# A change to a kernel

A Trainium2 kernel in raw Bass. Each change is traced through the code before it is run; then its result is given, and at the end why.

## The inputs

From the reference program:

~~~python
D_MODEL = 1024
BATCH = 1
SEQ = 256
DEPTH = 2
N_MIXERS = 2
N_CONV_LAYERS = (DEPTH + 1) // 2
N_POOL_LAYERS = DEPTH // 2
CONV_WIDTH = 3
POOL_WINDOWS = (2, 4, 8, 16)
N_POOL_GROUPS = len(POOL_WINDOWS)
POOL_GROUP_W = D_MODEL // N_POOL_GROUPS
N_KEYS = 128
N_EXPERTS = N_KEYS * N_KEYS
PEER_HEADS = 8
PEER_TOPK = 16
D_QUERY = 256
D_HALF = D_QUERY // 2
TOK_CHUNK = 128
N_MOD = 6
EPS = 1e-6
kernel_name = "hybrid_shortconv_pool_peer_adaln"
_drawn_inputs = setup_inputs
def setup_inputs(seed: int = 0) -> dict:
    key = jax.random.key(seed)
    ks = jax.random.split(key, 20)
    D = D_MODEL
    nrm = lambda k, shape, s: jax.random.normal(k, shape, jnp.float32) * s
    inv = D ** -0.5
    return {
        "x": nrm(ks[0], (BATCH, SEQ, D), 1.0),
        "c": nrm(ks[1], (BATCH, D), 1.0),
        "norm1_g": 1.0 + nrm(ks[2], (DEPTH, D), 0.05),
        "norm2_g": 1.0 + nrm(ks[3], (DEPTH, D), 0.05),
        "w_mod": nrm(ks[4], (DEPTH, D, N_MOD * D), 0.5 * inv),
        "b_mod": nrm(ks[5], (DEPTH, N_MOD * D), 0.02),
        "conv_w_in": nrm(ks[6], (N_CONV_LAYERS, D, 3 * D), inv),
        "conv_w": nrm(ks[7], (N_CONV_LAYERS, CONV_WIDTH, D), CONV_WIDTH ** -0.5),
        "conv_w_out": nrm(ks[8], (N_CONV_LAYERS, D, D), inv),
        "pool_w_in": nrm(ks[9], (N_POOL_LAYERS, D, D), inv),
        "pool_w_grp": nrm(ks[10], (N_POOL_LAYERS, N_POOL_GROUPS, POOL_GROUP_W, POOL_GROUP_W), POOL_GROUP_W ** -0.5),
        "pool_scale": 1.0 + nrm(ks[11], (N_POOL_LAYERS, D), 0.1),
        "pool_w_out": nrm(ks[12], (N_POOL_LAYERS, D, D), inv),
        "peer_w_q": nrm(ks[13], (DEPTH, D, PEER_HEADS * D_QUERY), inv),
        "peer_k1": nrm(ks[14], (DEPTH, N_KEYS, D_HALF), D_HALF ** -0.5),
        "peer_k2": nrm(ks[15], (DEPTH, N_KEYS, D_HALF), D_HALF ** -0.5),
        "peer_u": nrm(ks[16], (DEPTH, N_EXPERTS, D), inv),
        "peer_v": nrm(ks[17], (DEPTH, N_EXPERTS, D), 0.5),
        "final_g": 1.0 + nrm(ks[18], (D,), 0.05),
    }
def setup_inputs(seed=0):
    import zlib
    import numpy as np
    out = dict(_drawn_inputs(seed))
    spreads = {}
    factors = {}
    for name, (base, spread) in spreads.items():
        noise = np.random.default_rng([zlib.crc32(name.encode()), seed]).standard_normal(out[name].shape)
        drawn = base * np.exp(spread * noise) if base else spread * noise
        out[name] = __import__('jax').numpy.asarray(drawn.astype(out[name].dtype))
    for name, factor in factors.items():
        out[name] = (out[name] * factor).astype(out[name].dtype)
    return out
~~~

## The kernel

This version passes the check below. Parts that the changes do not touch are left out, as marked.

~~~python
from contextlib import ExitStack
import concourse.bass as bass
from concourse import mybir
F32 = mybir.dt.float32
F32R = mybir.dt.float32r
BF16 = mybir.dt.bfloat16
U32 = mybir.dt.uint32
ALU = mybir.AluOpType
ACT = mybir.ActivationFunctionType
AX_X = mybir.AxisListType.X
P = 128
D = 1024
DC = D // P
T = 256
TC = T // P
LAYERS = 2
NEXT = 5
MODS = 6
HEADS = 8
KEYS = 128
TOPK = 16
HALF = KEYS // 2
EPS = 1e-6
RING = 4
AHEAD = 3
WINDOWS = (16, 8, 4, 2)
PAD = max(WINDOWS)
TAPS = 3
SET = 8
SETS = P // SET
PAIRS = SET // 2
LATE_T = 64
LATE_UP = 108
LATE_SETS = LATE_T // SET
LAYER_SETS = 2 * SETS - LATE_SETS
WAYS = 4
LATE_S = LATE_T * WAYS // P
LATE_K = TOPK // WAYS
LATE_GROUPS = HALF // 2
TURN = 76
FIRST_SET = 80
BANKS = 4
FOLDS = BANKS + KEYS - FIRST_SET
PARTS = 3
CHUNK = 1024
CHUNKS = KEYS * P // CHUNK
WRING = 4
WTILES = 2
GROUPS = KEYS // WTILES
LOWEST = -3.0e38
C_C, C_N1, C_N2 = 0, 8, 24
C_BM = 40
C_CW = C_BM + LAYERS * MODS * DC
C_PS = C_CW + TAPS * DC
C_FG = C_PS + DC
C_IOTA = C_FG + DC
C_EYE = C_IOTA + P
C_CNT = C_EYE + P
SMALL = C_CNT + len(WINDOWS) * PAD
HEAD = [(1, 0, 1), (1, 1, 1), (1, 2, 2), (1, 4, 2), (1, 6, 2), (0, 0, 2), (0, 2, 2), (0, 4, 2), (0, 6, 1), (0, 7, 1)]
STREAM = [[("conv_in", 24), ("conv_out", 8), ("query", 16), ("up", KEYS), ("down", KEYS)],
          [("pool_in", 8), ("pool_group", 4), ("pool_out", 8), ("query", 16), ("up", KEYS), ("down", KEYS)]]
def places():
    at, n = {}, 0
    for layer, runs in enumerate(STREAM):
        for name, tiles in runs:
            at[layer, name] = n
            n += tiles
    return at, n
class Steps:
    def __init__(self, eng, sem):
        self.eng, self.sem, self.n = eng, sem, 0
    def did(self, ins):
        ins.then_inc(self.sem, 1)
        self.n += 1
        return self.n
    def need(self, value):
        self.eng.wait_ge(self.sem, value)
    def link(self, ins):
        self.need(self.did(ins))
def program(nc, small, x_in, k_t, w_mod, conv_in, conv_out, query, up, down, pool_in, pool_group, pool_out,
            x_spill, out):
    AT, TILES = places()
    tiles_of = {("conv_in", 0): conv_in, ("conv_out", 0): conv_out, ("pool_in", 1): pool_in,
                ("pool_group", 1): pool_group, ("pool_out", 1): pool_out}
    for layer in range(LAYERS):
        for name, src in (("query", query), ("up", up), ("down", down)):
            tiles_of[name, layer] = src[layer]
    with ExitStack() as ctx:
        def sb(name, shape, dt):
            return ctx.enter_context(nc.sbuf_tensor(name, shape, dt))
        def sem(name):
            return ctx.enter_context(nc.semaphore(name))
        A = sb("acts", [P, KEYS * T], F32)
        raw = sb("raw", [P, RING, D], F32)
        high = [sb(f"high{s}", [P, DC, P], F32R) for s in range(RING)]
        low = [sb(f"low{s}", [P, DC, P], F32R) for s in range(RING)]
        mov = sb("mov", [P, DC, 2, T], F32R)
        mov_h, mov_l = mov[:, :, 0], mov[:, :, 1]
        sm = sb("sm", [P, SMALL], F32)
        mod = sb("mod", [P, MODS * DC], F32)
        gs = sb("gs", [P, DC], F32)
        cact = sb("cact", [P, DC], F32)
        ctmp = sb("ctmp", [P, DC], F32)
        ones = sb("ones", [P, P], F32)
        eps = sb("eps", [P, 1], F32)
        warm = sb("warm", [P, 1], F32)
        zeros = sb("zeros", [P, P], BF16)
        same32 = sb("same32", [P, P], F32)
        added = sb("added", [P, T], F32)
        GT0, DEST = added[:, 0:P], added[:, P:T].bitcast(U32)
        tok = sb("tok", [P, 1], F32)
        idx1 = sb("idx1", [P, P], BF16)
        idx2 = sb("idx2", [P, P], BF16)
        gate = sb("gate", [P, P // 2, PARTS, 2], BF16)
        wt = [added[:]] + [mov_h[:, RING + n].bitcast(F32) for n in range(WRING - 1)]
        table = [nc.dram_tensor(f"table{n}", (P * KEYS * P, 1), F32, kind="Internal").ap() for n in range(LAYERS)]
        rows = [v.rearrange("(p n) one -> p (n one)", p=P) for v in table]
        table2 = [nc.dram_tensor(f"late{n}", (P * KEYS * LATE_T, 1), F32, kind="Internal").ap() for n in range(LAYERS)]
        rows2 = [v.rearrange("(p n) one -> p (n one)", p=P) for v in table2]
        shelf = [nc.dram_tensor(f"shelf{n}", (LATE_S, P, 2 * P // WAYS), F32, kind="Internal").ap() for n in range(LAYERS)]
        wt2 = [mov_l[:, RING + n, 0:WTILES * LATE_T].bitcast(F32) for n in range(WRING)]
        hot1 = sb("hot1", [P, 2, PAIRS, PARTS, HALF, 2], BF16)
        hot2 = sb("hot2", [P, 2, PAIRS, P, 2], BF16)
        gate_rest = hot2[:].rearrange("p a b c d -> p (a b c d)").bitcast(F32)[:, 0:P]
        LN = P // WAYS
        spare = [gate[:, 0:LATE_T // 2].rearrange("p h n two -> p (h n two)").bitcast(F32)[:, 0:2 * LN],
                 idx1[:, 0:LATE_T].bitcast(F32), idx2[:, 0:LATE_T].bitcast(F32)]
        LATE_AT = [spare[0][:, 0:LN].bitcast(U32), spare[1].bitcast(U32)]
        LATE_GATE = [spare[0][:, LN:2 * LN], spare[2]]
        iota = sm[:, C_IOTA:C_IOTA + KEYS].bitcast(BF16).rearrange("p (n two) -> p n two", two=2)
        eye = sm[:, C_EYE:C_EYE + P]
        def part(a, n):
            return A[:, a:a + n]
        X = part(0, DC * T).rearrange("p (c t) -> p c t", c=DC)
        mtile = part(2048, 2 * D).rearrange("p (s n) -> p s n", s=2)
        ntile = part(10240, NEXT * D).rearrange("p (s n) -> p s n", s=NEXT)
        macc = part(4096, MODS * D).rearrange("p (m n) -> p m n", m=MODS)
        keys = part(15360, 2 * P).rearrange("p (s n) -> p s n", s=2)
        msum = part(16064, MODS * D // 32).rearrange("p (m n) -> p m n", m=MODS)
        B0 = HALF * T
        mhead = part(B0, 2 * DC * D).rearrange("p (m k n) -> p m k n", m=2, k=DC)
        xr = part(13312, DC * T).rearrange("p (c t) -> p c t", c=DC)
        SQ0 = 11264
        sq = part(SQ0, DC * T).rearrange("p (c t) -> p c t", c=DC)
        sd = part(10240, TC)
        rstd = part(10240 + TC, TC)
        total = part(10240 + 3 * T, T)
        diag = part(10240 + 2 * TC, T).rearrange("p (c t) -> p c t", c=TC)
        vp = part(B0, 2 * (T + 2)).rearrange("p (s t) -> p s t", s=2)
        cs = part(B0 + 1024, 2 * T).rearrange("p (s t) -> p s t", s=2)
        cv = part(B0 + 1536, 3 * T).rearrange("p (s t) -> p s t", s=3)
        Z = part(B0 + 2560, DC * T).rearrange("p (c t) -> p c t", c=DC)
        UP = part(B0 + 4864, DC * (PAD + T)).rearrange("p (c t) -> p c t", c=DC)
        W1 = part(B0 + 7168, 2 * (PAD + T)).rearrange("p (c t) -> p c t", c=2)
        W2 = part(B0 + 7936, 2 * (PAD + T)).rearrange("p (c t) -> p c t", c=2)
        WS = part(B0 + 8704, 2 * PAD).rearrange("p (c t) -> p c t", c=2)
        ROWS = TC * HEADS
        E = part(B0, TC * D).rearrange("p (tc n) -> p tc n", tc=TC)
        B1 = TURN * T
        Q = part(B1, 2 * HEADS * T).rearrange("p (n t) -> p n t", n=2 * HEADS)
        S = part(B1 + 4096, ROWS * 2 * KEYS)
        EQ = part(B1 + 8192, 2 * 2 * TOPK * TOPK)
        o = B1 + 9216
        SC = part(o, T)
        FL = part(o + 256, T).bitcast(U32)
        IDX = part(o + 512, 2 * T).bitcast(U32)
        LPLACE = part(o, P)
        PACK = part(o + 256, 2 * P).rearrange("p (q a n) -> p q a n", q=WAYS, a=2)
        AB = part(o + 1024, 4 * TOPK).bitcast(U32)
        EX = part(o + 1088, 2 * T)
        GT1 = part(o + 1600, P)
        PLACE = part(o + 1600 + P, TOPK)
        SUM = part(o + 1856, ROWS)
        RS = part(o + 1872, ROWS)
        twice = part(15616, KEYS).bitcast(BF16).rearrange("p (n two) -> p n two", two=2)
        nothing = hot2[:].rearrange("p a b c d -> p (a b c d)").bitcast(F32)
        own = part(15616 + KEYS, P)
        v16 = part(o + 1888, 4 * TOPK).rearrange("p (r s n) -> p r s n", r=2, s=2)
        s3 = part(o + 1952, 4 * KEYS).rearrange("p (r s n) -> p r s n", r=2, s=2)
        cand = part(o + 2464, 2 * TOPK * TOPK).rearrange("p (r n) -> p r n", r=2)
        cand2 = part(o + 2976, 2 * TOPK * TOPK).rearrange("p (r n) -> p r n", r=2)
        def psum(name, n):
            return ctx.enter_context(nc.psum_tensor(name, [P, n, 512], F32))
# ... lines 185 to 189 left out
        low_ready = sem("low_ready")
# ... lines 191 to 219 left out
        picked, landed, weighed = sem("picked"), sem("landed"), sem("weighed")
        zeroed = [sem(f"zeroed{n}") for n in range(LAYERS)]
        wt_in = [sem(f"wt_in{n}") for n in range(WRING)]
        packed, shelved, fetched = sem("packed"), sem("shelved"), sem("fetched")
        zeroed2 = [sem(f"zeroed2_{n}") for n in range(LAYERS)]
        late_in = [sem(f"late_in{n}") for n in range(LATE_S)]
        wt2_in = [sem(f"wt2_in{n}") for n in range(WRING)]
        weighed2 = sem("weighed2")
# ... lines 228 to 240 left out
        GROUP = range(AT[1, "pool_group"], AT[1, "pool_group"] + 4)
        def tile_row(s):
            return raw[:, s]
        def taken_of(n, v):
            return v[:, 0:D // 2] if isinstance(n, int) and n in GROUP else v
        def flat(t):
            return t[:].rearrange("p a b -> p (a b)")
        def side(m):
            return acc[:, m % 4] if m % 4 < 2 else ps[:, m % 4 - 2]
        def turned_back(c):
            b = (ps, acc)[c // 4]
            return b[:, c % 4 // 2, (c % 2) * T:(c % 2 + 1) * T]
        block = ctx.enter_context(nc.Block())
        @block.sync
        def _(sp):
# ... lines 256 to 258 left out
            def load(layer, name, j, s):
                n0 = AT[layer, name]
                static = isinstance(j, int)
                if not static or n0 + j >= RING:
                    sp.wait_ge(low_ready, j + (n0 - RING + 1))
                src = tiles_of[name, layer]
                src = src[j] if static else src[bass.ds(j, 1)].rearrange("a p n -> (a p) n")
                sp.dma_start(tile_row(s), src).then_inc(raw_full[s], 16)
            def load_mod(layer, m, k, t, slot):
                sp.wait_ge(mtile_used, t + 1)
                sp.dma_start(mtile[:, slot], w_mod[layer, k * P:(k + 1) * P, m * D:(m + 1) * D]
                             ).then_inc(mtile_in[slot], 16)
# ... lines 271 to 286 left out
                for u in range(2 * DC):
                    if behind[u] == t:
                        load_mod(0, *mods[u], u, u % 2)
                if t in shift2:
                    n = shift2[t]
                    sp.wait_ge(macc_done, 1)
                    if n >= 2:
                        sp.wait_ge(shift2_in[n % 2], (n // 2) * 16)
                    sp.dma_start(mhead[:, 1, n], w_mod[0, n * P:(n + 1) * P, 3 * D:4 * D]
                                 ).then_inc(shift2_in[n % 2], 16)
            def run(layer, name, tiles, first=0):
                with sp.Fori(0, tiles // RING) as i:
                    for s in range(RING):
                        load(layer, name, i * RING + (first + s), s)
            def clear(layer, at):
                cols = bass.ds(at, CHUNK) if not isinstance(at, int) else slice(at, at + CHUNK)
                sp.dma_start(rows[layer][:, cols], nothing).then_inc(zeroed[layer], 16)
            def clear_late(layer, n):
                at = HALF * LATE_T + n * CHUNK
                sp.dma_start(rows2[layer][:, at:at + CHUNK], nothing).then_inc(zeroed2[layer], 16)
            sp.wait_ge(const_ready, 5)
            for layer in range(LAYERS):
                if layer == 1:
                    run(1, "pool_in", 8)
                    for q in range(4):
                        sp.wait_ge(low_ready, GROUP[q] - RING + 1)
                        sp.dma_start(raw[:, q, 0:D // 2], pool_group[q][:, 0:D // 2]).then_inc(raw_full[q], 16)
                    run(1, "pool_out", 8)
                for j in range(16):
                    load(layer, "query", j, j % RING)
                    if j % 2:
                        k = j // 2
                        if layer == 0:
                            sp.wait_ge(shift2_used, k + 1)
                        else:
                            sp.wait_ge(z_ready, DC)
                        sp.dma_start(mhead[:, 1, k], w_mod[layer, k * P:(k + 1) * P, 5 * D:6 * D]
                                     ).then_inc(gate2_in[k], 16)
                    elif layer == 0:
                        clear(0, j // 2 * CHUNK)
                if layer == 0:
                    for j in range(8):
                        load(0, "up", j, j % RING)
                        clear(0, (8 + j) * CHUNK)
                    with sp.Fori(0, CHUNKS // 2) as i:
                        for s in range(RING):
                            load(0, "up", i * RING + (8 + s), s)
                            if s % 2:
                                clear(1, i * (2 * CHUNK) + s // 2 * CHUNK)
                    done = 8 + CHUNKS // 2 * RING
                    for n in range(LAYERS * LATE_T * HALF // CHUNK):
                        load(0, "up", done + n, n % RING)
                        clear_late(n % LAYERS, n // LAYERS)
                    done += LAYERS * LATE_T * HALF // CHUNK
                else:
                    done = 0
                run(layer, "up", LATE_UP - done, done)
                sp.wait_ge(shelved, 16 * LATE_S * (layer + 1))
                sp.wait_ge(hot1_ready, layer * LAYER_SETS + LATE_SETS)
                sp.dma_start(spare[0], shelf[layer][0]).then_inc(fetched, 16)
                for n in (1, 2):
                    sp.dma_start(spare[n], shelf[layer][1][:, (n - 1) * LN:n * LN]).then_inc(fetched, 16)
                run(layer, "up", KEYS - LATE_UP, LATE_UP)
                def fetch(i, s, free):
                    if free is not None:
                        sp.wait_ge(weighed, free)
                    n = WTILES * P
                    at = i * (WRING * n) + s * n
                    cols = bass.ds(at, n) if not isinstance(at, int) else slice(at, at + n)
                    sp.dma_start(wt[s], rows[layer][:, cols]).then_inc(wt_in[s], 16)
                for j in range(2 * RING):
                    load(layer, "down", j, j % RING)
                    if j == 0:
                        sp.wait_ge(landed, 16 * TOPK * HEADS * (layer + 1))
                    elif j == RING - 1:
                        sp.wait_ge(product, AT[layer, "down"] + RING)
                    for q in ({0: (0,), RING - 1: (1, 2, 3)}.get(j, ())):
                        fetch(0, q, layer * GROUPS - WRING + q + 1 if layer else None)
                with sp.Fori(0, (HALF - 2 * RING) // RING) as i:
                    for s in range(RING):
                        load(layer, "down", i * RING + (2 * RING + s), s)
                        fetch(i + 1, s, i * WRING + (layer * GROUPS + s + 1))
                for q in range(RING):
                    load(layer, "down", HALF + q, q)
                    fetch(GROUPS // WRING - 1, q, (layer + 1) * GROUPS - 2 * WRING + q + 1)
                sp.wait_ge(wl_ready, (2 * layer + 1) * HALF)
                sp.wait_ge(spilled, 16 * (layer + 1))
                sp.dma_start(A[:, 0:DC * T], x_spill).then_inc(reloaded, 16)
                if layer == 1:
                    run(1, "down", HALF - RING, HALF + RING)
                else:
                    sp.dma_start(keys, k_t[1]).then_inc(keys_in, 16)
                    for j in range(HALF):
                        if j >= RING:
                            load(0, "down", HALF + j, j % RING)
                        if j % 8 < NEXT:
                            t = j // 8 * NEXT + j % 8
                            m, k = t // DC, t % DC
                            sp.wait_ge(next_used, t + 1)
                            sp.dma_start(ntile[:, j % 8], w_mod[1, k * P:(k + 1) * P, m * D:(m + 1) * D]
                                         ).then_inc(next_in[j % 8], 16)
            for n in range(4):
                sp.wait_ge(xr_done, 4 * DC + 2 * n + 2)
                sp.dma_start(out[:, 2 * n * T:(2 * n + 2) * T],
                             A[:, B0 + 2 * n * T:B0 + (2 * n + 2) * T]).then_inc(stored, 16)
            sp.wait_ge(stored, 4 * 16)
        @block.gpsimd
        def _(pool):
            nc.gpsimd.memset(ones[:], 1.0).then_inc(const_ready, 1)
            nc.gpsimd.memset(eps[:], EPS).then_inc(const_ready, 1)
            nc.gpsimd.memset(zeros[:], 0.0).then_inc(const_ready, 1)
            nc.gpsimd.memset(macc[:, 2:MODS].rearrange("p m n -> p (m n)"), 0.0).then_inc(const_ready, 1)
            nc.gpsimd.memset(nothing, 0.0).then_inc(const_ready, 1)
            def add_gates(layer, p):
                pool.wait_ge(picked, layer * HEADS + p + 1)
                if layer or p:
                    pool.wait_ge(landed, 16 * TOPK * (layer * HEADS + p))
                for k in range(TOPK):
                    col = p * TOPK + k
                    nc.gpsimd.indirect_dma_start(
                        table[layer], bass.IndirectOffsetOnAxis(ap=DEST[:, col:col + 1], axis=0),
                        GT0[:, col:col + 1], None,
                        compute_op=ALU.add).then_inc(landed, 16)
            def add_late(layer, n, k):
                h, m = n // LATE_S, n % LATE_S
                if k == 0 and (layer or h):
                    pool.wait_ge(late_in[m], 16 * LATE_K * (layer * HEADS + h))
                col = h * LATE_K + k
                nc.gpsimd.indirect_dma_start(
                    table2[layer], bass.IndirectOffsetOnAxis(ap=LATE_AT[m][:, col:col + 1], axis=0),
                    LATE_GATE[m][:, col:col + 1], None,
                    compute_op=ALU.add).then_inc(late_in[m], 16)
            def fetch_late(layer, i, s, free):
                if free is not None:
                    pool.wait_ge(weighed2, free)
                n = WTILES * LATE_T
                at = i * (WRING * n) + (HALF * LATE_T + s * n)
                cols = bass.ds(at, n) if not isinstance(at, int) else slice(at, at + n)
                nc.gpsimd.dma_start(wt2[s], rows2[layer][:, cols]).then_inc(wt2_in[s], 16)
            for layer in range(LAYERS):
                pool.wait_ge(zeroed[layer], 16 * CHUNKS)
                for p in range(HEADS):
                    add_gates(layer, p)
                pool.wait_ge(landed, 16 * TOPK * HEADS * (layer + 1))
                pool.wait_ge(zeroed2[layer], 16 * (LATE_T * HALF // CHUNK))
                pool.wait_ge(fetched, 16 * 3 * (layer + 1))
                for n in range(LATE_S * HEADS):
                    for k in range(LATE_K):
                        add_late(layer, n, k)
                pool.wait_ge(product, AT[layer, "down"] + RING)
                for n in range(LATE_S):
                    pool.wait_ge(late_in[n], 16 * LATE_K * HEADS * (layer + 1))
                for s in range(WRING):
                    fetch_late(layer, 0, s, layer * LATE_GROUPS - WRING + s + 1 if layer else None)
                with pool.Fori(0, LATE_GROUPS // WRING - 1) as i:
                    for s in range(WRING):
                        fetch_late(layer, i + 1, s, i * WRING + (layer * LATE_GROUPS + s + 1))
        @block.scalar
        def _(act):
            act.sem_inc(evac_act, 2)
            act.sem_inc(evac_dve, 2)
            def round_tile(n, s):
                act.wait_ge(product, n + 1)
                nc.scalar.activation(taken_of(n, flat(high[s])), taken_of(n, tile_row(s)), ACT.Copy
                                     ).then_inc(high_ready, 1)
            def arrived(k, s):
                act.wait_ge(raw_full[s], k * 16)
            def ahead(i, n0, s):
                t = s + AHEAD
                arrived(i + (n0 // RING + t // RING + 1), t % RING)
                round_tile(i * RING + (n0 + t), t % RING)
            def second_half(i, n, bank_, to):
                act.wait_ge(product, i * RING + (n + 1 + RING))
                nc.scalar.activation(to, bank_[:, T:2 * T], ACT.Copy).then_inc(half_out, 1)
            def load_table(func):
                warm_count[0] += 1
                nc.scalar.activation(warm[:], eps[:], func).then_inc(warmed, 1)
                act.wait_ge(warmed, warm_count[0])
            warm_count = [0]
            def square(c):
                nc.scalar.activation(sq[:, c], X[:, c], ACT.Square).then_inc(sq_done, 1)
            def norm(k):
                if k == 0:
                    act.wait_ge(x_in_s, 16)
                    for c in range(DC):
                        square(c)
                elif k % 2:
                    act.dma_start(x_spill, flat2(X)).then_inc(spilled, 16)
                act.wait_ge(stat_done, k + 1)
                nc.scalar.activation(sd, gp[:, 0, 0:TC], ACT.Sqrt, bias=eps[:, 0:1],
                                     scale=1.0 / D).then_inc(sd_done, 1)
                if k == 4:
                    return
                if k == 0:
                    for n in range(AHEAD):
                        arrived(1, n)
# ... lines 483 to 489 left out
            def flat2(v):
                return v.rearrange("p c t -> p (c t)")
            def split_z(free, ready):
                for c in range(DC):
                    act.wait_ge(*free(c))
                    act.wait_ge(*ready(c))
                    nc.scalar.activation(mov_h[:, c], Z[:, c], ACT.Copy).then_inc(mh_done, 1)
            def only_round(n0, tiles):
                with act.Fori(0, tiles // RING) as i:
                    for s in range(RING):
                        ahead(i, n0, s)
            def conv_in_rounds(n0):
                for t in range(3 * DC - 1):
                    ahead(t // RING, n0, t % RING)
                    if t % 3 == 0:
                        act.wait_ge(evac_dve, 2 + t)
                        act.wait_ge(product, n0 + t + 1 + RING)
                        nc.scalar.activation(cs[:, t // 3 % 2], ps[:, t % 2, 0:T], ACT.Copy).then_inc(evac_dve, 1)
                split_z(lambda c: (freed, c + 1), lambda c: (evac_dve, 2 + 3 * (c + 1)))
                ahead((3 * DC - 1) // RING, n0, (3 * DC - 1) % RING)
            def round_and_square(n0, evac0):
                for c in range(DC + 1):
                    if c < DC:
                        ahead(c // RING, n0, c % RING)
                    if c:
                        act.wait_ge(evac_dve, 2 + evac0 + c)
                        nc.scalar.activation(sq[:, c - 1], X[:, c - 1], ACT.Square).then_inc(sq_done, 1)
# ... lines 517 to 520 left out
            load_table(ACT.Sqrt)
            for layer in range(LAYERS):
                norm_k = 2 * layer
                norm(norm_k)
# ... lines 525 to 561 left out
                def gelu(i, first, s):
                    ahead(i, n0 + first, s)
                    act.wait_ge(product, i * RING + (n0 + first + s + 1 + RING))
                    nc.scalar.activation(A[:, bass.ds(i * (RING * T) + (first + s) * T, T)],
                                         ps[:, s % 2, 0:T], ACT.Gelu).then_inc(evac_act, 1)
                def gelus(first, trips):
                    with act.Fori(0, trips) as i:
                        for s in range(RING):
                            gelu(i, first, s)
# ... lines 571 to 588 left out
                def place(i, s):
                    return A[:, bass.ds(i * (RING * T) + (FIRST_SET + s) * T, T)]
                def gelu_sum(i, s):
                    act.wait_ge(folded, i * RING + (k0 + s + 1))
                    nc.scalar.activation(place(i, s), place(i, s), ACT.Gelu).then_inc(evac_act, 1)
# ... lines 594 to 596 left out
                act.wait_ge(packed, layer + 1)
                for n in range(LATE_S):
                    t = LATE_T // LATE_S
                    act.dma_start(shelf[layer][n].rearrange("(q t) n -> t q n", q=WAYS),
                                  PACK[n * t:(n + 1) * t].rearrange("p q a n -> p q (a n)")).then_inc(shelved, 16)
                trips = (KEYS - FIRST_SET) // RING - 2
# ... lines 603 to 607 left out
                def last_gelu(j):
                    act.wait_ge(folded, k0 + j - FIRST_SET + 1)
                    h = A[:, j * T:(j + 1) * T]
                    nc.scalar.activation(h, h, ACT.Gelu).then_inc(evac_act, 1)
                def weight(g, s, group, late=None):
                    act.wait_ge(weighed, group + (layer * GROUPS + 1))
                    if late is not None:
                        act.wait_ge(weighed2, late + (layer * LATE_GROUPS + 1))
                    nc.scalar.activation(mov_h[:, s], A[:, bass.ds(g * T, T)] if not isinstance(g, int)
                                         else A[:, g * T:(g + 1) * T], ACT.Copy).then_inc(wh_ready, 1)
# ... lines 618 to 655 left out
                def evac(b):
                    act.wait_ge(acc_done, 3 * layer + b + 1)
                    nc.scalar.activation(E[:, b % 2, (b // 2) * 512:(b // 2 + 1) * 512], acc[:, b, :], ACT.Copy
                                         ).then_inc(acc_out_act, 1)
                def squares(c0):
                    for c in range(c0, c0 + DC // 2):
                        act.wait_ge(x_ready, layer * DC + c + 1)
                        square(c)
# ... lines 664 to 674 left out
        def _(dve):
            steps = Steps(dve, step)
            did, need, link = steps.did, steps.need, steps.link
            def turn(v, n):
                return v.rearrange("p (r n) -> p r n", n=n)
            def rest_of(n):
                if n < TILES:
                    dve.wait_ge(high_ready, n + 1)
                    w = taken_of(n, flat(high[n % RING])).bitcast(F32)
                    nc.vector.tensor_tensor(taken_of(n, flat(low[n % RING])), taken_of(n, tile_row(n % RING)),
                                            w, ALU.subtract).then_inc(low_ready, 1)
            def slot(n):
                rest_of(n + AHEAD)
# ... lines 688 to 698 left out
            def add_mod(m, tile, k, first):
                c = cact[:, k:k + 1]
                if first:
                    return nc.vector.tensor_scalar(macc[:, m], tile, c, None, ALU.mult)
                return nc.vector.scalar_tensor_tensor(macc[:, m], tile, c, macc[:, m], ALU.mult, ALU.add)
            def head_mod(m):
                for n, (block_, k0, ks) in enumerate(HEAD):
                    if block_ == m:
                        dve.wait_ge(mhead_in[n], 16)
                        for k in range(k0, k0 + ks):
                            link(add_mod(m, mhead[:, m, k], k, k == 0))
                dve.sem_inc(macc_done, 1)
# ... lines 711 to 726 left out
            def quarters(m):
                nc.vector.tensor_reduce(msum[:, m], macc[:, m].rearrange("p (j i) -> p j i", i=32), AX_X, ALU.add,
                                        apply_transpose=True).then_inc(quarters_done, 1)
# ... lines 730 to 755 left out
                def scaled(c):
                    dst = xr[:, c] if k < 4 else A[:, B0 + c * T:B0 + (c + 1) * T]
                    nc.vector.scalar_tensor_tensor(dst, X[:, c], weight[:, c:c + 1], gp[:, 0, T:2 * T], ALU.mult,
                                                   ALU.mult).then_inc(xr_done, 1)
                def rest(c):
                    moved[0] += 1
                    dve.wait_ge(mh_done, moved[0])
                    nc.vector.scalar_tensor_tensor(mov_l[:, c], xr[:, c], shift[:, c:c + 1],
                                                   mov_h[:, c].bitcast(F32), ALU.add,
                                                   ALU.subtract).then_inc(ml_done, 1)
# ... lines 766 to 780 left out
            def split_z(c0=0, c1=DC):
                for c in range(c0, c1):
                    moved[0] += 1
                    dve.wait_ge(mh_done, moved[0])
                    nc.vector.tensor_tensor(mov_l[:, c], Z[:, c], mov_h[:, c].bitcast(F32),
                                            ALU.subtract).then_inc(ml_done, 1)
            def bank(n0, j):
                slot(n0 + j)
                dve.wait_ge(product, n0 + j + 1 + RING)
                return ps[:, j % 2, 0:T]
            def use_mtile(m, k, t, slot_):
                dve.wait_ge(mtile_in[slot_], t)
                add_mod(m, mtile[:, slot_], k, False).then_inc(mtile_used, 1)
            def shift2(c):
                dve.wait_ge(shift2_in[c % 2], (c // 2 + 1) * 16)
                if c:
                    dve.wait_ge(shift2_used, c)
                add_mod(3, mhead[:, 1, c], c, c == 0).then_inc(shift2_used, 1)
            def residual(n0, layer):
                t0 = layer * (DC - 2)
                def add_squares(c):
                    if c >= 2:
                        dve.wait_ge(total_done, t0 + c - 1)
                    dve.wait_ge(sq_done, (2 * layer + 1) * DC + c + 1)
                    nc.vector.tensor_tensor(total, sq[:, 0] if c == 1 else total, sq[:, c],
                                            ALU.add).then_inc(total_done, 1)
# ... lines 807 to 828 left out
            def retrieval(layer, n0):
                tile = [0]
                def beside():
                    slot(n0 + tile[0])
                    tile[0] += 1
                def four(p):
                    return [(r, side, S[:, (2 * p + r) * 2 * KEYS + side * KEYS:][:, 0:KEYS])
                            for r in range(2) for side in range(2)]
                def index(p, r, side):
                    a = ((2 * p + r) * 2 + side) * TOPK
                    return IDX[:, a:a + TOPK]
                def best(p, r):
                    a = (2 * p + r) * TOPK
                    return SC[:, a:a + TOPK], FL[:, a:a + TOPK]
                def numbers(p):
                    cols = slice(2 * p * TOPK, 2 * (p + 1) * TOPK)
                    two = SC[:, cols].rearrange("p (r k) -> p r k", r=2)
                    top, total_ = RS[:, 2 * p:2 * p + 2], SUM[:, 2 * p:2 * p + 2]
                    n = 2 * TOPK
# ... lines 848 to 865 left out
                    dve.wait_ge(soft_exp, HEADS * layer + p + 1)
                    summed = did(nc.vector.tensor_reduce(total_, two, AX_X, ALU.add))
                    yield
                    need(summed)
# ... lines 870 to 883 left out
                    for r, to in ((0, GT0), (1, GT1)):
                        nc.vector.tensor_tensor(to[:, one], two[:, r], top[:, r:r + 1].broadcast_to([P, TOPK]),
                                                ALU.mult)
                    need(placed)
# ... lines 888 to 972 left out
                if layer == 0:
                    for n in range(LAYERS):
                        dve.wait_ge(zeroed[n], 16 * CHUNKS)
                        dve.wait_ge(zeroed2[n], 16 * (LATE_T * HALF // CHUNK))
                nc.vector.tensor_copy(idx1[:], gp[:, 0, 0:P]).then_inc(turned_out, 1)
                nc.vector.tensor_copy(idx2[:], gp[:, 0, P:2 * P]).then_inc(turned_out, 1)
                full = gp[:, 1, 0:P].rearrange("p (h two) -> p h two", two=2)
                rest = gate_rest.rearrange("p (h two) -> p h two", two=2)
                link(nc.vector.tensor_copy(gate[:, :, 0], full))
                nc.vector.tensor_tensor(rest, full, gate[:, :, 0], ALU.subtract).then_inc(turned_out, 1)
                dve.wait_ge(turned_out, 3 * (layer + 1))
                link(nc.vector.tensor_copy(gate[:, :, 1], rest))
                link(nc.vector.tensor_tensor(rest, rest, gate[:, :, 1], ALU.subtract))
                link(nc.vector.tensor_copy(gate[:, :, 2], rest))
            def pack():
                t = slice(0, LATE_T)
                def ways(v):
                    return v[t].rearrange("p (h q k) -> p h q k", h=HEADS, q=WAYS)
                def to(a):
                    return PACK[t, :, a].rearrange("p q (h k) -> p h q k", h=HEADS)
                link(nc.vector.scalar_tensor_tensor(LPLACE[t], EX[t, T + P:2 * T], float(KEYS), EX[t, P:T],
                                                    ALU.mult, ALU.add))
                nc.vector.tensor_copy(to(1), ways(GT1))
                done = did(nc.vector.tensor_scalar(to(0).bitcast(U32), ways(LPLACE), float(LATE_T), tok[t, 0:1],
                                                   ALU.mult, ALU.add))
                need(done)
                dve.sem_inc(packed, 1)
            def hots(half, k):
                u = k % 2
                def over(v, n):
                    v = v[:, k * SET:(k + 1) * SET].rearrange("p (h two) -> p h two", two=2)
                    return v.unsqueeze(2).broadcast_to([P, PAIRS, n, 2])
                def number(a, b):
                    return iota[:, a:b].unsqueeze(1).broadcast_to([P, PAIRS, b - a, 2])
                eq = hot1[:, u, :, PARTS - 1]
                same = did(nc.vector.tensor_tensor(eq, number(half * HALF, (half + 1) * HALF), over(idx1, HALF),
                                                   ALU.is_equal))
                nc.vector.tensor_tensor(hot2[:, u], number(0, P), over(idx2, P), ALU.is_equal)
                need(same)
                parts = gate[:, k * PAIRS:(k + 1) * PAIRS].rearrange("p h n two -> p (h n) two")
                nc.vector.tensor_tensor(
                    hot1[:, u].rearrange("p h n e two -> p (h n) e two"),
                    eq.unsqueeze(2).broadcast_to([P, PAIRS, PARTS, HALF, 2]).rearrange("p h n e two -> p h n (e two)"),
                    parts.unsqueeze(2).broadcast_to([P, PAIRS * PARTS, HALF, 2]), ALU.mult).then_inc(hot1_ready, 1)
            def weigh(layer, half, k):
                u = k % 2
                dve.wait_ge(scattered, layer * LAYER_SETS + half * (SETS - LATE_SETS) + k + 1)
                a = A[:, half * B0:half * B0 + HALF * T].rearrange("p (g t) -> p g t", t=T)
                a = a[:, :, P + k * SET:P + (k + 1) * SET]
                g = gp[:, u, :].rearrange("p (t g) -> p g t", t=SET)
                nc.vector.tensor_tensor(a, a, g, ALU.mult).then_inc(weighted, 1)
            def weigh_first(layer, q):
                dve.wait_ge(wt_in[q % WRING], 16 * (layer * (GROUPS // WRING) + q // WRING + 1))
                a = A[:, WTILES * q * T:WTILES * (q + 1) * T].rearrange("p (g t) -> p g t", t=T)[:, :, 0:P]
                nc.vector.tensor_tensor(a, a, wt[q % WRING].rearrange("p (g t) -> p g t", t=P),
                                        ALU.mult).then_inc(weighed, 1)
            def weigh_late(layer, q):
                dve.wait_ge(wt2_in[q % WRING], 16 * (layer * (LATE_GROUPS // WRING) + q // WRING + 1))
                g0 = HALF + WTILES * q
                a = A[:, g0 * T:(g0 + WTILES) * T].rearrange("p (g t) -> p g t", t=T)[:, :, P:P + LATE_T]
                nc.vector.tensor_tensor(a, a, wt2[q % WRING].rearrange("p (g t) -> p g t", t=LATE_T),
                                        ALU.mult).then_inc(weighed2, 1)
            halves = [0]
            def fold(bank_, at):
                halves[0] += 1
                dve.wait_ge(half_out, halves[0])
                return nc.vector.tensor_tensor(A[:, at:at + T], bank_[:, 0:T], A[:, at:at + T], ALU.add)
            def two_sets(half, k):
                for n in range(2):
                    weigh(layer, half, k + n)
                for n in range(2, 4):
                    if k + n < SETS:
                        hots(half, k + n)
            for layer in range(LAYERS):
                if layer == 0:
                    norm(0, lambda: finish_mod(0, 0, 1))
# ... lines 1049 to 1088 left out
                else:
# ... lines 1090 to 1092 left out
                    def window(g, w):
                        dve.wait_ge(evac_dve, 2 + 32 + 2 * g + 2)
                        src, span, spare = UP[:, 2 * g:2 * g + 2], 1, [W1, W2]
                        end = PAD + T
                        while span < w:
                            dst = spare[0]
                            lo = 2 * span - 1
                            link(nc.vector.tensor_tensor(dst[:, :, lo:end], src[:, :, lo:end],
                                                         src[:, :, lo - span:end - span], ALU.add))
                            src, span, spare = dst, 2 * span, spare[::-1]
                        u = UP[:, 2 * g:2 * g + 2]
                        z = Z[:, 2 * g:2 * g + 2]
# ... lines 1105 to 1148 left out
                def low_weight(g):
                    if g < KEYS:
                        s = g % RING
                        dve.wait_ge(wh_ready, g + (layer * KEYS + 1))
                        nc.vector.tensor_tensor(mov_l[:, s], A[:, g * T:(g + 1) * T], mov_h[:, s].bitcast(F32),
                                                ALU.subtract).then_inc(wl_ready, 1)
# ... lines 1155 to 1161 left out
                for j in range(FIRST_SET, KEYS):
# ... lines 1163 to 1166 left out
                    if j == FIRST_SET + 16:
                        dve.wait_ge(shelved, 16 * LATE_S * (layer + 1))
                    slot(n0 + j)
                    fold(side(j - FIRST_SET), j * T).then_inc(folded, 1)
# ... lines 1171 to 1221 left out
                def evac(b):
                    nc.vector.tensor_copy(E[:, b % 2, (b // 2) * 512:(b // 2 + 1) * 512], acc[:, b, :]
                                          ).then_inc(acc_out_dve, 1)
                def add_to_x(c0):
                    for c in range(c0, c0 + DC // 2):
                        if c % 2 == 0:
                            dve.wait_ge(back, (layer * DC + c) // 2 + 1)
                        nc.vector.scalar_tensor_tensor(X[:, c], turned_back(c),
                                                       mod[:, 5 * DC + c:5 * DC + c + 1], X[:, c],
                                                       ALU.mult, ALU.add).then_inc(x_ready, 1)
# ... lines 1232 to 1250 left out
        def _(pe):
# ... lines 1252 to 1254 left out
            def mod_products(m, c0=0, c1=DC):
                for c in range(c0, c1):
                    ins = nc.tensor.matmul(gp[:, 1, m * DC + c:m * DC + c + 1], macc[:, m, c * P:(c + 1) * P],
                                           ones[:, 0:1], start=True, stop=True)
                return ins
            def sum_mod(m):
                if sums[0]:
                    pe.wait_ge(mod_taken, 4 * sums[0])
                sums[0] += 1
                mod_products(m).then_inc(msum_done, 1)
            quartered = [0]
            def add_quarters(m0, m1):
                pe.wait_ge(mod_taken, 4 * sums[0])
                sums[0] += 1
                quartered[0] += m1 - m0
                pe.wait_ge(quarters_done, quartered[0])
                n = D // 32
                nc.tensor.matmul(gp[:, 1, m0 * n:m1 * n], same32[:],
                                 msum[:, m0:m1].rearrange("p m n -> p (m n)"),
                                 start=True, stop=True).then_inc(msum_done, 1)
            def keep_warm(n):
                for _ in range(n):
                    nc.tensor.matmul(acc[:, 3, 0:P], zeros[:], zeros[:], start=True, stop=True)
            def token_sums(src, first, last):
                for tc in range(TC):
                    ins = nc.tensor.matmul(gp[:, 0, tc:tc + 1], src[:, tc * P:(tc + 1) * P], ones[:, 0:1],
                                           start=(first and tc == 0), stop=last, skip_group_check=True)
                if last:
                    ins.then_inc(stat_done, 1)
            def square_sums(k, c0, c1):
                for c in range(c0, c1):
                    pe.wait_ge(sq_done, DC * k + c + 1)
                    token_sums(sq[:, c], c == 0, c == DC - 1)
            def total_sums(k):
                pe.wait_ge(total_done, (k // 2 + 1) * (DC - 2))
                token_sums(total, True, False)
                square_sums(k, DC - 1, DC)
            def spread(k):
                for tc in range(TC):
                    pe.wait_ge(diag_done, TC * k + tc + 1)
                    ins = nc.tensor.matmul(gp[:, 0, T + tc * P:T + (tc + 1) * P], ones[:], diag[:, tc],
                                           start=True, stop=True)
                ins.then_inc(spread_done, 1)
            moved = [0]
            def moving(c):
                pe.wait_ge(ml_done, moved[0] * DC + c + 1)
# ... lines 1301 to 1304 left out
                def one(s, w, m, c, first, last):
                    return nc.tensor.matmul(ps[:, s, 0:T], w[s][:, c], m[:, c], start=first, stop=last)
# ... lines 1307 to 1326 left out
            def three(dst, s, c, mv, first, last, skip=False):
                for n, (w, m) in enumerate(((high, mov_h), (high, mov_l), (low, mov_h))):
                    ins = nc.tensor.matmul(dst, w[s][:, c], m[:, mv], start=(first and n == 0),
                                           stop=(last and n == 2), skip_group_check=skip)
                return ins
# ... lines 1332 to 1364 left out
            def run(layer, name, tiles, evac, evac0, behind_norm=False):
                if behind_norm:
                    first_two(layer, name, evac, evac0)
                for s in range(2 if behind_norm else 0, RING):
                    project(layer, name, 0, s, evac, evac0)
                n = tiles // RING - 2
                if n:
                    with pe.Fori(0, n) as i:
                        for s in range(RING):
                            project(layer, name, i, RING + s, evac, evac0)
                for s in range(tiles - RING, tiles):
                    project(layer, name, 0, s, evac, evac0, name == "conv_in" and s == tiles - 1)
                if name != "query":
                    moved[0] += 1
            for layer in range(LAYERS):
                out_act = layer * (16 + KEYS)
                if layer == 0:
# ... lines 1382 to 1422 left out
                def up_tile(i, first, s, per=RING):
                    pe.wait_ge(low_ready, i * per + (n0 + first + s + 1))
                    pe.wait_ge(evac_act, i * per + (out_act + 16 + first + s + 1))
                    for c in range(DC):
                        ins = three(ps[:, s % 2, 0:T], s % RING, c, c, c == 0, c == DC - 1)
                    ins.then_inc(product, 1)
# ... lines 1429 to 1441 left out
                def scatter(half, i, k, per=0):
                    k0 = layer * LAYER_SETS + half * SETS
                    u = k % 2
                    pe.wait_ge(hot1_ready, i * per + (k0 + k + 1))
                    for j in range(SET):
                        for n in range(PARTS):
                            ins = nc.tensor.matmul(gp[:, u, j * HALF:(j + 1) * HALF], hot2[:, u, j // 2, :, j % 2],
                                                   hot1[:, u, j // 2, n, :, j % 2], start=(n == 0),
                                                   stop=(n == PARTS - 1))
                    ins.then_inc(scattered, 1)
# ... lines 1452 to 1468 left out
                def late_tile(i, s, freeing=False):
                    pe.wait_ge(low_ready, i * 12 + (n0 + FIRST_SET + s + 1))
                    pe.wait_ge(folded, i * 12 + (layer * FOLDS + s + 1))
                    side_by_side(side(s), s % RING, freeing).then_inc(product, 1)
                    if s % 6 == 3:
                        scatter(0, i, s // 6 * 2, 4)
                        scatter(0, i, s // 6 * 2 + 1, 4)
# ... lines 1476 to 1486 left out
                    def down_banks(s, banks, closing, opening=False):
                        for b in banks:
                            tok = slice(b % 2 * P, (b % 2 + 1) * P)
                            cols = slice(b // 2 * 512, (b // 2 + 1) * 512)
                            for n, (v, w) in enumerate(((high, mov_h), (low, mov_h), (high, mov_l))):
                                ins = nc.tensor.matmul(acc[:, b, :], w[:, s, tok], flat(v[s])[:, cols],
                                                       start=(opening and n == 0),
                                                       stop=(closing and n == 2), skip_group_check=True)
                            if closing and b < 3:
                                ins.then_inc(acc_done, 1)
                        return ins
                    def arrived(i, s, per=RING):
                        pe.wait_ge(low_ready, i * per + (n0 + half * HALF + s + 1))
                        pe.wait_ge(wl_ready, i * per + (layer * KEYS + half * HALF + s + 1))
                    def down_tile(i, s, per=RING, opening=False):
                        arrived(i, s, per)
                        down_banks(s % RING, range(4), False, opening).then_inc(product, 1)
# ... lines 1504 to 1528 left out
                def turn_back(c0):
                    pe.wait_ge(acc_out_act, 2 * layer + c0 // 4 + 1)
                    pe.wait_ge(acc_out_dve, 2 * layer + c0 // 4 + 1)
                    for c in range(c0, c0 + DC // 2):
                        for tc in range(TC):
                            ins = nc.tensor.transpose(turned_back(c)[:, tc * P:(tc + 1) * P],
                                                      E[:, tc, c * P:(c + 1) * P], eye)
                        if c % 2:
                            ins.then_inc(back, 1)
# ... lines 1538 to 1550 left out
def kernel(**inputs):
# ... lines 1552 to 1555 left out
    def chunks(v):
        v = v.reshape(-1, DC, P)
        return v.transpose(2, 0, 1).reshape(P, -1)
    def tiles(w):
        k, n = w.shape
        return w.reshape(k // P, P, n // P, P).transpose(2, 1, 0, 3).reshape(n // P, P, k)
# ... lines 1562 to 1571 left out
    order = [g * DC + j for j in range(DC) for g in (1, 2, 0)]
    grp = a["pool_w_grp"][0][::-1].reshape(4, 2, P, 2, P).transpose(0, 2, 3, 1, 4).reshape(4, P, 4 * P)
    arrays = {
# ... lines 1575 to 1580 left out
        "query": np.stack([tiles(w) for w in a["peer_w_q"]]),
        "up": a["peer_u"].reshape(LAYERS, KEYS, P, DC, P).transpose(0, 1, 4, 3, 2).reshape(LAYERS, KEYS, P, D),
        "down": a["peer_v"].reshape(LAYERS, KEYS, P, D),
        "pool_in": pool_in,
        "pool_group": np.concatenate([grp, np.zeros_like(grp)], axis=2),
# ... lines 1586 to 1589 left out
    for name, v in arrays.items():
        arrays[name] = v = np.ascontiguousarray(v)
        args.append(nc.dram_tensor(name, v.shape, mybir.dt.from_np(v.dtype), kind="ExternalInput").ap())
    x_spill = nc.dram_tensor("x_spill", (P, DC * T), F32, kind="Internal").ap()
    out = nc.dram_tensor("out", (P, DC * T), F32, kind="ExternalOutput").ap()
# ... lines 1595 to 1599 left out
~~~

## The check

Each version is built for the chip and then run in the instruction-level simulator with its race detector on. The run must end, and the outputs must be finite and agree with the reference within bounds. A version can fail by a data race, a semaphore race, a deadlock, NaN or inf, wrong values, a read of memory that it has not written, or a refusal by the build. The simulator fills memory that was never written with NaN and refuses most reads of bytes that still belong to an earlier tile.

## Change 1, to the kernel above

~~~diff
--- before.py
+++ after.py
@@ -29,11 +29,11 @@
 SET = 8
 SETS = P // SET
 PAIRS = SET // 2
-LATE_T = 64
-LATE_UP = 108
+LATE_T = 80
+LATE_UP = 112
 LATE_SETS = LATE_T // SET
 LAYER_SETS = 2 * SETS - LATE_SETS
-WAYS = 4
+WAYS = 8
 LATE_S = LATE_T * WAYS // P
 LATE_K = TOPK // WAYS
 LATE_GROUPS = HALF // 2
@@ -124,10 +124,11 @@
         hot2 = sb("hot2", [P, 2, PAIRS, P, 2], BF16)
         gate_rest = hot2[:].rearrange("p a b c d -> p (a b c d)").bitcast(F32)[:, 0:P]
         LN = P // WAYS
-        spare = [gate[:, 0:LATE_T // 2].rearrange("p h n two -> p (h n two)").bitcast(F32)[:, 0:2 * LN],
-                 idx1[:, 0:LATE_T].bitcast(F32), idx2[:, 0:LATE_T].bitcast(F32)]
-        LATE_AT = [spare[0][:, 0:LN].bitcast(U32), spare[1].bitcast(U32)]
-        LATE_GATE = [spare[0][:, LN:2 * LN], spare[2]]
+        old = gate[:, 0:LATE_T // 2].rearrange("p h n two -> p (h n two)").bitcast(F32)
+        spare = [old[:, n * 2 * LN:(n + 1) * 2 * LN] for n in range(LATE_S - 2)]
+        spare += [v[:, 0:LATE_T].bitcast(F32)[:, 0:2 * LN] for v in (idx1, idx2)]
+        LATE_AT = [v[:, 0:LN].bitcast(U32) for v in spare]
+        LATE_GATE = [v[:, LN:2 * LN] for v in spare]
         iota = sm[:, C_IOTA:C_IOTA + KEYS].bitcast(BF16).rearrange("p (n two) -> p n two", two=2)
         eye = sm[:, C_EYE:C_EYE + P]
         def part(a, n):
@@ -343,9 +344,8 @@
                 run(layer, "up", LATE_UP - done, done)
                 sp.wait_ge(shelved, 16 * LATE_S * (layer + 1))
                 sp.wait_ge(hot1_ready, layer * LAYER_SETS + LATE_SETS)
-                sp.dma_start(spare[0], shelf[layer][0]).then_inc(fetched, 16)
-                for n in (1, 2):
-                    sp.dma_start(spare[n], shelf[layer][1][:, (n - 1) * LN:n * LN]).then_inc(fetched, 16)
+                for n in range(LATE_S):
+                    sp.dma_start(spare[n], shelf[layer][n]).then_inc(fetched, 16)
                 run(layer, "up", KEYS - LATE_UP, LATE_UP)
                 def fetch(i, s, free):
                     if free is not None:
@@ -429,7 +429,7 @@
                     add_gates(layer, p)
                 pool.wait_ge(landed, 16 * TOPK * HEADS * (layer + 1))
                 pool.wait_ge(zeroed2[layer], 16 * (LATE_T * HALF // CHUNK))
-                pool.wait_ge(fetched, 16 * 3 * (layer + 1))
+                pool.wait_ge(fetched, 16 * LATE_S * (layer + 1))
                 for n in range(LATE_S * HEADS):
                     for k in range(LATE_K):
                         add_late(layer, n, k)
~~~

### Trace

1. The hunks in order.
- Constants: `LATE_T` 64 to 80, `LATE_UP` 108 to 112, `WAYS` 4 to 8. Derived: `LATE_SETS` 8 to 10, `LAYER_SETS` 24 to 22, `LATE_S` 2 to 5, `LATE_K` 4 to 2. These size `table2`, `shelf`, `wt2`, `PACK`, and the sync loops over "up".
- `spare`, `LATE_AT`, `LATE_GATE`: five views in `gate`, `idx1`, `idx2` instead of three.
- Sync: one DMA per shelf slice into its spare, incrementing `fetched`.
- GpSimd: the wait on `fetched` becomes 16 * `LATE_S` per layer.

2. Shapes of the late list. `LN` = 128 // 8 = 16, equal to `HEADS * LATE_K` = 16. `shelf` is (5, 128, 32). `PACK` has 256 words as q = 8, a = 2, n = 16. In the shelving loop t = 80 // 5 = 16, and `"(q t) n -> t q n"` with q = 8 gives 16 x 8 x 32, against `PACK[n * 16:(n + 1) * 16]` flattened to 16 x 8 x 32. The shapes agree, and `shelved` gets 80 per layer, which the `16 * LATE_S * (layer + 1)` waits expect.

3. Do the spares fit in dead bytes? `gate[:, 0:40]` holds 40 * 3 * 2 = 240 bf16, or 120 fp32; three slices of 32 use 96. `idx1[:, 0:80]` gives 40 fp32 and 32 are used. `hots` for set k reads `idx1` and `idx2` columns from 8k and `gate` pairs from 4k. Sets 0 to 9 end at column 80 and pair 40, and sync waits `hot1_ready` for `LATE_SETS` = 10 before writing. That wait counts the multiplies that read `gate`, and `hot2`'s compare, which reads `idx2`, stands before each on the in-order Vector queue. The region is closed for the first half; the exact placement of second-half sets lies in lines left out.

4. Fetch and scatter-add counts. `fetched` gets 5 * 16 = 80 per layer, and GpSimd waits `16 * LATE_S * (layer + 1)`. `add_late` runs n = 0..39, h = n // 5, m = n % 5, col = h * 2 + k, up to 15. `late_in[m]` gets 2 * 8 * 16 per layer, matching `16 * LATE_K * HEADS * (layer + 1)`. The row number is at most 16384 * 80 = 1310720, below 2^24, so fp32 arithmetic holds it exactly.

5. `wt2` takes `0:160` of a 256-column slot. `fetch_late` moves n = 160 columns with trip stride 640, starting at 64 * 80 = 5120; the last start is 5120 + 7 * 640 + 480 = 10080, ending at 10240, the row width 128 * 80. This closes.

6. Clearing the late tables. `LAYERS * LATE_T * HALF // CHUNK` = 2 * 80 * 64 // 1024 = 10, formerly 8. Each layer gets five chunks of 1024 from 5120 to 10240, and `zeroed2` reaches 80, as its waits ask. The clears are complete, but each carries a load of one "up" tile in layer 0.

7. Does the tile stream stay in phase with the four raw slots? Layer 0: tiles 0 to 7 load with `j % RING`; the `Fori` of 8 trips loads 8 to 39 in slots 0 to 3. `done = 8 + CHUNKS // 2 * RING` = 40. The loop of ten loads tiles 40 to 49 at `n % RING`: tile 48 in slot 0, tile 49 in slot 1. `done` is then 50, where it was 48 before.

8. Next comes `run(layer, "up", LATE_UP - done, done)` = `run(0, "up", 62, 50)`. `sp.Fori(0, tiles // RING)` makes 15 trips, 60 tiles. The body is `load(layer, name, i * RING + (first + s), s)`: tile 50 goes to slot 0, tile 51 to slot 1, tile 52 to slot 2. By the ring rule tile 50 belongs in slot 2. The run ends at tile 109, and the next run begins at `LATE_UP` = 112, so tiles 110 and 111 are never loaded. Formerly 108 - 48 = 60 divided by 4 exactly, with 48 a multiple of 4.

9. What protects slot 0 when tile 50 is issued? `sp.wait_ge(low_ready, j + (n0 - RING + 1))` asks only that the remainder of tile 46 is made. Slot 0 holds tile 48, issued two loads before. No wait on `raw_full[0]` stands in sync between the two.

10. Could tile 48 already have been consumed? `round_tile` waits `product, n + 1`; since a finished tile t is elsewhere awaited as t + 1 + `RING`, tile 48's rounding needs tile 44's product. Vector forms tile 46's remainder in `slot(43)`, `rest_of(n + AHEAD)`, behind the rounding of tile 46, which needs only tile 42's product. So `low_ready` for 46 does not imply product 44, let alone the rounding of 48 or the subtraction that reads `tile_row(0)` for it. The write of tile 50 is therefore unordered with the ScalarE and VectorE reads of tile 48. It is also unordered with tile 48's own DMA write: the Trainium skill's DMA page states that two DMAs through the same engine are not ordered and that only the full completion semaphore shows landing. This is a data race in `raw[:, 0]`, and tile 51 repeats it in slot 1.

11. Further effects. Both DMAs increment `raw_full[0]` while possibly in flight together, so ScalarE's wait for tile 48 can be met by mixed increments: a semaphore race by the same fault. Tile 50's consumer reads slot 2, which next receives tile 52, so values would be wrong too.

12. The end of the layer. Slots 2 and 3 received 12 + 15 + 4 = 31 "up" loads, not 32. Rounding up-tile 126 needs the 32nd in slot 2; the next load there is "down" 2, which waits `low_ready` for up-tile 126. That is a hang, but it comes about 76 tiles after the overwrite. Layer 1 has `done` = 0 and 112 tiles, in phase.

13. Weighing. The spare layout, shelf counts and late scatter close on their printed lines. The stream misalignment at tile 50 does not. The unordered overwrite of slot 0 is met first and follows from the issue order; the shared `raw_full[0]` increments are a close second, and the hang is later. No operand found would make the build refuse. The forecast is a data race on `raw`.

Verdict before the run: it fails with a data race (chance of passing: 3 in 100).

### Result

The version failed with a data race.

~~~text
RaceCondition: Single-core race (core 0)
WRITE(raw) without proper synchronization with prior op WRITE(raw) that updates raw_full0 to 400, but this WRITE only waited on raw_full0 >= 384. Both are SDMA packets (numbered per (queue, engine) ring, over the whole run, in the order their producers registered them): prior is packets on HWDGE queue of SP (qSPDynamicHW) engines 0,1,2,3,4,5,6,7,8,9,10,11,12,13,14,15 (#180 on engine 0); current is packets on HWDGE queue of SP (qSPDynamicHW) engines 0,1,2,3,4,5,6,7,8,9,10,11,12,13,14,15 (#184 on engine 0): same ring (engine 0), but no packet from #180 up to (not including) #184 carries DMB or W [cut]
Prior Instruction I-345 :  SP DMACopy wait:S[low_ready]>=93 out=[dt.float32@raw_set:[[4096, 128], [1, 1024]]] in=[dt.float32@up_set+6291456:[[1024, 128], [1, 1024]]] queue=qSPDynamicHW mode=Copy oob_is_err=True cce_op=AluOpType.bypass single_packet=False ant_dge_precooked=True  update:S[raw_full0]+=16
Current Instruction I-366 :  SP DMACopy out=[dt.float32@raw_set:[[4096, 128], [1, 1024]], R64[SP_bcreg0_lo:SP_bcreg0_hi]] in=[dt.float32@up_set:R[SP_tmp_364][[1024, 128], [1, 1024]], R64[SP_bcreg0_lo:SP_bcreg0_hi]] queue=qSPDynamicHW mode=Copy oob_is_err=True cce_op=AluOpType.bypass single_packet=False ant_dge_precooked=True  update:S[raw_full0]+=16
~~~

## Trying a fix

Steps 7 to 10 of the trace found this fault. `I-345` loads up-tile 48 into slot 0 (`low_ready` 93 = 48 + 48 - 3) as its 25th load, bringing `raw_full0` to 400. `I-366` is tile 50's load, covered only to 384. The message is cut after its ring note.

~~~diff
--- before.py
+++ after.py
@@ -336,8 +336,11 @@
                                 clear(1, i * (2 * CHUNK) + s // 2 * CHUNK)
                     done = 8 + CHUNKS // 2 * RING
-                    for n in range(LAYERS * LATE_T * HALF // CHUNK):
+                    clears = LAYERS * LATE_T * HALF // CHUNK
+                    beside = -(-clears // RING) * RING
+                    for n in range(beside):
                         load(0, "up", done + n, n % RING)
-                        clear_late(n % LAYERS, n // LAYERS)
-                    done += LAYERS * LATE_T * HALF // CHUNK
+                        if n < clears:
+                            clear_late(n % LAYERS, n // LAYERS)
+                    done += beside
                 else:
                     done = 0
~~~

Twelve loads, ten of them with a clear, take tiles 40 to 51 through slots 0 to 3 three times. `done` becomes 52, and the next run loads 60 tiles in 15 full trips, ending at 111, so no tile is skipped and the later slot counts return to 32 each. `zeroed2` still reaches 80 per layer. The remaining risk lies in left-out PE and Vector lines that place the ten first-half and six second-half sets, and in reuse of the five spares. Chance of passing: 77 in 100.

The patched version passed the check.

The run confirms that rounding the side-by-side loads up to a multiple of `RING` removes the reported race and lets the version pass; the patched version was not run on a chip. The patch cures the fault, with every clear and the whole change kept; two loads merely have no clear beside them. The other place to mend is `run`, which would need the slot `(first + s) % RING` and a tail for the two left-over tiles. The try miscounts the sets: `LAYER_SETS` = 22 is sixteen first-half and six second-half sets, and ten is only the number of first-half sets that sync waits for before it writes the spares.

## Why change 1 failed

The rule comes from the message and the Trainium skill's DMA page: two DMAs that write the same bytes are not ordered by sharing a ring, so on SP the second must be issued behind a wait that implies the first one's completion, for example one on its full completion count or on a consumer that waited for it. Before the change `done` was 48, a multiple of `RING`, so each load's wait for the remainder made four tiles earlier covered the tile in its own slot.

A chip would be harmed: tile 48 can be overwritten, and two tiles are never loaded (not run).

The trace in hindsight. The forecast was right, and by the true cause: steps 7 to 9 found it. The message confirms the write against write pair; the reads of step 10 are not named.

Step 12 is false in placing the hang at up-tile 126; its counts for the 32nd load of slot 2 are true, but the stream stops earlier. Before the last "up" run slot 2 has 12 + 15 = 27 loads. Up-tile 110 needs the 28th, which is the load of tile 114, and that load waits for tile 110's remainder. So the hang comes at tile 110, and "about 76 tiles after" should be 60 (not run).

The patched version's `done` of 52 removes the hang, the mixed increments and the wrong slot too.

Steps 3 and 10 lean partly on left-out calls.

To carry over. When a changed constant sets the trip count of a loop that also feeds a slot ring, check that the running tile count stays a multiple of the ring and that the following `tiles // RING` divides exactly, or take the slot from the tile number and load the left-over tiles, because each load's wait protects a slot only while tile number and slot stay in phase.
